# A change to a kernel

A Trainium2 kernel in raw Bass. Each change is traced through the code before it is run; then its result is given, and at the end why.

## The inputs

From the reference program:

~~~python
D_MODEL = 1024
BATCH = 1
SEQ = 512
DEPTH = 1
DEC_BATCH = 8
DEC_SEQ = 1
PAST_LEN = 2048
PAGE_SIZE = 128
MLA_HEADS = 8
MLA_NOPE = 64
MLA_ROPE = 32
MLA_V = 64
MLA_Q_RANK = 384
MLA_KV_RANK = 256
MLA_ROW = MLA_KV_RANK + MLA_ROPE
DSA_HEADS = 8
DSA_KV_HEADS = 2
DSA_HEAD_DIM = 64
DSA_GROUP = DSA_HEADS // DSA_KV_HEADS
IDX_HEADS = 8
IDX_DIM = 64
TOPK_MAX = 256
D_MIX = MLA_HEADS * MLA_V + DSA_HEADS * DSA_HEAD_DIM
N_BUCKETS = 32
MAX_DISTANCE = 128
ROPE_THETA = 10000.0
D_FF = ((8 * D_MODEL + 3 * 256 - 1) // (3 * 256)) * 256
Q_BLOCK = 128
EPS = 1e-6
IN_SPLITS = (MLA_Q_RANK, MLA_KV_RANK, MLA_ROPE,
             DSA_HEADS * DSA_HEAD_DIM, DSA_KV_HEADS * DSA_HEAD_DIM, DSA_KV_HEADS * DSA_HEAD_DIM,
             IDX_HEADS * IDX_DIM, IDX_DIM, IDX_HEADS)
D_IN = sum(IN_SPLITS)
MLA_SCALE = (MLA_NOPE + MLA_ROPE) ** -0.5
DSA_SCALE = DSA_HEAD_DIM ** -0.5
IDX_SCALE = (IDX_DIM * IDX_HEADS) ** -0.5
kernel_name = 'hymba_mla_dsa_adaln_decode_step'
~~~

The reference program's inputs, by name, type and shape:

~~~text
x_prompt: float32 [1, 512, 1024]
x_sample: float32 [8, 1, 1024]
c_prompt: float32 [1, 1024]
c_sample: float32 [8, 1024]
cache_mla: float32 [1, 160, 128, 288]
cache_kv: float32 [1, 160, 128, 2, 2, 64]
cache_idx: float32 [1, 160, 128, 64]
page_table: int32 [8, 16]
rel_bias: float32 [32, 8]
w_ada: float32 [1, 1024, 6144]
b_ada: float32 [1, 6144]
g_norm_mix: float32 [1, 1024]
g_norm_ffn: float32 [1, 1024]
w_in: float32 [1, 1024, 2024]
g_q_lat: float32 [1, 384]
w_uq: float32 [1, 384, 8, 96]
g_kv_lat: float32 [1, 256]
w_ukv: float32 [1, 256, 8, 128]
g_mla_q_nope: float32 [1, 64]
g_mla_q_rope: float32 [1, 32]
g_mla_k_nope: float32 [1, 64]
g_mla_k_rope: float32 [1, 32]
g_dsa_q: float32 [1, 64]
g_dsa_k: float32 [1, 64]
g_out: float32 [1, 1024]
w_out: float32 [1, 1024, 1024]
w_ffn_in: float32 [1, 1024, 5632]
w_ffn_out: float32 [1, 2816, 1024]
~~~

## The kernel

This version passes the check below. Parts that the changes do not touch are left out, as marked.

~~~python
from contextlib import ExitStack
import numpy as np
import concourse.bass as bass
from concourse import mybir
F32 = mybir.dt.float32
F32R = mybir.dt.float32r
I32 = mybir.dt.int32
ALU = mybir.AluOpType
ACT = mybir.ActivationFunctionType
AXX = mybir.AxisListType.X
RMAX = bass.bass_isa.ReduceOp.max
RADD = bass.bass_isa.ReduceOp.add
D, SEQ, NB, PAST, PAGE = 1024, 512, 8, 2048, 128
NPG = PAST // PAGE
H, NOPE, ROPE, VD = 8, 64, 32, 64
QK = NOPE + ROPE
QR, KVR = 384, 256
ROW = KVR + ROPE
HD, IDX = 64, 64
TOPK_P, TOPK_S = min(256, SEQ // 4), min(256, (PAST + 1) // 4)
# ... lines 21 to 23 left out
T = SEQ + NB
HT = T // 2
KD = D // 128
KF = DFF // 128
MLA_SCALE = float(QK) ** -0.5
DSA_SCALE = float(HD) ** -0.5
IDX_SCALE = float(IDX * 8) ** -0.5
NEG = -1e30
TAKEN = -3e38
C_KV, C_KR, C_Q, C_K, C_V, C_QI, C_KI, C_WI = 384, 640, 672, 1184, 1312, 1440, 1952, 2016
G_MIX, G_FFN, G_OUT, G_QL, G_KVL, G_Q, G_KN, G_KR, G_DQ, G_DK, N_GAIN = 0, 8, 16, 24, 27, 29, 30, 30, 31, 32, 33
# ... lines 35 to 63 left out
    near = bucket(255 - np.arange(384))
    far = bucket(PAST - np.arange(PAST + 1))
    onehot = (np.concatenate([near, far])[None, :] == np.arange(NBUCK)[:, None]).astype(f)
    cext = np.zeros((128, 512), f)
# ... lines 68 to 89 left out
def build(nc, a, o):
    U = units()
    stack = ExitStack()
    with stack as ctx:
        place = {}
        def sb(name, shape, dt=F32):
            place[name] = (nc.sbuf_base + 31) // 32 * 32
            return ctx.enter_context(nc.sbuf_tensor(name, shape, dt))
# ... lines 98 to 100 left out
        def sem(name):
            if name not in sems:
                sems[name] = ctx.enter_context(nc.semaphore(name))
            return sems[name]
# ... lines 105 to 107 left out
        r1 = sb("r1", [128, 8320])
        qiz = sb("qiz", [128, 8, T])
        wring = sb("wring", [128, 5632])
        latT = sb("latT", [128, 2, T])
        kT = sb("kT", [128, T])
        vT = sb("vT", [128, T])
# ... lines 114 to 116 left out
        msk = sb("msk", [128, 1152])
# ... lines 118 to 122 left out
        gT = sb("gT", [128, N_GAIN + 48])
        epsc = sb("epsc", [128, 1])
        cext = sb("cext", [128, 512])
        wtok = sb("wtok", [128, 5, 8])
        psA = ctx.enter_context(nc.psum_tensor("psA", [128, 2, 2, 512], F32))
        psV = ctx.enter_context(nc.psum_tensor("psV", [128, 2, 2, 512], F32))
        ident, flip, ones = mats[:, 0, :], mats[:, 1, :], mats[:, 2, :]
        block64, block96, rot96 = mats[:, 3, :], mats[0:QK, 4, 0:QK], mats[0:QK, 5, 0:QK]
        qcat, kcat, qz = wide[:, 0:8, :], wide[:, 8:16, :], wide[:, 16:24, :]
# ... lines 132 to 139 left out
        sqx = r1[:, 0:KD * T].rearrange("p (k t) -> p k t", k=KD)
        sq = r1[:, 0:4 * T].rearrange("p (k t) -> p k t", k=4)
        raw = r1[:, 4 * T:6 * T].rearrange("p (k t) -> p k t", k=2)
        sd = r1[:, 8 * T:10 * T].rearrange("p (k t) -> p k t", k=2)
# ... lines 144 to 148 left out
        grow = r1[:, 7824:7856]
        hsq = [wring[:, x * 768:(x + 1) * 768] for x in range(2)]
# ... lines 151 to 157 stand in the diff
        A_SS = nA; nA += 1
# ... lines 159 to 170 left out
        IQ = [(qt, h) for qt in range(1, 4) for h in range(H)]
        STEP = [("q", t) for t in range(5)] + [("k", t) for t in range(4)]
        V_H = nV; nV += len(STEP)
        A_IQ, A_B = [], []
# ... lines 175 to 180 left out
        V_BIAS = nV; nV += 3
# ... lines 182 to 190 left out
        AT = [(g, qt, h) for g in range(2) for qt in range(4) for h in range(H)]
        A_PT, V_S = nA, nV
# ... lines 193 to 196 left out
        A_KD, V_SD = nA, nV
        nA += 4 * NB; nV += 2
# ... lines 199 to 205 stand in the diff
        nA += PADA; nV += PADV
        A_G, V_U = nA, nV
# ... lines 208 to 213 left out
        sS = r1[:, 3072:4608].rearrange("p (s n) -> p s n", s=3)
        sP = r1[:, 4608:6144].rearrange("p (s n) -> p s n", s=3)
# ... lines 216 to 221 stand in the diff
        by_sample = lambda x: wring[:, x * 136:(x + 1) * 136].rearrange("p (b s) -> p b s", b=NB)
        sct, key_i, key_hi, key_lo, above, equal, before = (by_sample(x) for x in range(7))
        as_int = lambda w: w.bitcast(I32)
        thr, cand, step_up, counts, room = (wring[:, 952 + 8 * x:960 + 8 * x] for x in range(5))
# ... lines 226 to 231 stand in the diff
        w1 = r1[:, 7168:8320]
# ... lines 233 to 237 left out
        small = sb("small", [128, 64])
# ... lines 239 to 246 left out
        ukT = hflat[0:64, 0:2048].rearrange("p (k n) -> p k n", k=2)
# ... lines 248 to 253 stand in the diff
        kx = [psV[:, x, :, 0:260] for x in range(2)]
        lps = [psA[:, x, 0, :] for x in range(2)]
        krps, ropeps, latp = psA[:, 0, 1, :], psA[:, 1, 1, 0:128], psA[:, 1, 1, 0:256]
        sq2 = [wring[:, 3072 + x * 512:3584 + x * 512] for x in range(2)]
        krow, krT, ropeS = wflat[:, 11264:11776], wring[:, 4096:4608], wring[:, 4608:4736]
        heads = lambda w: w.rearrange("p (h d) -> p h d", h=H)
# ... lines 260 to 276 left out
        odT = wflat[:, 10752:10816].rearrange("p (b h) -> p b h", b=NB)
# ... lines 278 to 283 stand in the diff
        yt = hT[:].rearrange("p a t -> p (a t)")[:, 0:2048].rearrange("p (s n) -> p s n", s=2)
# ... lines 285 to 312 left out
        sa = lambda n: psA[:, n % 2]
        sv = lambda n: psV[:, n % 2]
# ... lines 315 to 337 stand in the diff
        lat_turned, lat_high, lat_split, kx_full, kx_squared, kx_dotted, page_sums, ss_ready = (sem(x) for x in (
# ... lines 339 to 352 stand in the diff
        down_w = [sem(f"down_w{s}") for s in range(4)]
        down_used, w_high, w_split, x_high, x_split, a_high, a_split = (sem(x) for x in ("down_used", "w_high", "w_split", "x_high", "x_split", "a_high", "a_split"))
        h_squared, h_summed, h_root, h_ready, tab_loaded, gback_set = (sem(x) for x in ("h_squared", "h_summed", "h_root", "h_ready", "tab_loaded", "gback_set"))
# ... lines 356 to 462 left out
        def sp_tail(sp):
            wo = a["w_out"][0].rearrange("(k p) n -> p k n", p=128)
            wf = a["w_ffn_in"][0].rearrange("(k p) n -> p k n", p=128)
# ... lines 466 to 472 stand in the diff
            load(3, wo, 3 * 128)
# ... lines 474 to 511 left out
        def pe_program(pe):
# ... lines 513 to 752 left out
            for u in range(-1, NA + 2):
# ... lines 754 to 759 left out
                if u % 2 == 1 and 0 < u < NA:
                    pe.wait_ge(cnt_ready, u // 2 + 1)
                    pe.matmul(totals[:, 0:8], ones, counts, start=True, stop=True, skip_group_check=True).then_inc(cnt_total, 1)
                if 1 <= u <= NA:
# ... lines 764 to 782 stand in the diff
            pe.matmul(totals[:, 8:16], ones, ends[:, 0:8], start=True, stop=True, skip_group_check=True)
            pe.matmul(totals[:, 16:24], earlier, ends[:, 8:16], start=True, stop=True, skip_group_check=True).then_inc(cnt_total, 1)
            pe_decode(pe)
            pe_tail(pe)
        def pe_decode(pe):
# ... lines 788 to 815 left out
            def rope_turn(b):
# ... lines 817 to 822 stand in the diff
            def rope_product(b):
                pe.wait_ge(kr_taken, b + 1)
                if b >= 2:
                    pe.wait_ge(lat_out, b - 1)
                for c in range(4):
                    mm = pe.matmul(ropeps[:, c * 32:(c + 1) * 32], krT[:, c * 128:(c + 1) * 128], qrope[:, b, :], start=True, stop=True,
                                   skip_group_check=True)
                mm.then_inc(rope_full, 1)
            def weigh(b):
                pe.wait_ge(pm_ready, b + 1)
                pe.wait_ge(rope_taken, min(b + 2, NB))
                for j in range(NPG + 1):
                    rows = pgs[:, b % 2, j, 0:KVR] if j < NPG else tok[:, 4, 0:KVR]
# ... lines 836 to 845 stand in the diff
                b, j = divmod(m, NPG)
# ... lines 847 to 851 left out
                if j == 3:
# ... lines 853 to 858 stand in the diff
            pe.wait_ge(lat_out, NB)
            for k in range(2):
                for b in range(NB):
                    c = k * 64 + b * 8
                    mm = pe.matmul(sa(n)[:, 0, c:c + 8], olb[:, b, k * 128:(k + 1) * 128], sel[:, 64:72], start=True, stop=True,
                                   skip_group_check=True)
# ... lines 865 to 867 left out
            for h in range(H):
                for k in range(2):
                    mm = pe.matmul(sv(V_OV)[(h % 2) * 64:(h % 2) * 64 + 64, 0, (h // 2) * 8:(h // 2) * 8 + 8],
                                   wukv[:, k, h * 128 + 64:(h + 1) * 128], olT[:, k, :].rearrange("p (b h) -> p h b", b=NB)[:, h, :],
                                   start=(k == 0), stop=(k == 1), skip_group_check=True)
# ... lines 873 to 879 stand in the diff
# ... lines 880 to 919 left out
            for t in range(NB):
# ... lines 921 to 927 left out
                pe.matmul(psV[0:8, par, 1, 0:128], ptb[0:NB, par, NPG, :], tok[0:NB, 4, 416:544], start=False, stop=True,
                          skip_group_check=True).then_inc(d_pv, 1)
# ... lines 930 to 932 left out
            for b in range(NB):
# ... lines 934 to 947 stand in the diff
# ... lines 948 to 962 left out
# ... lines 963 to 969 stand in the diff
# ... lines 970 to 1010 left out
        def act_program(act):
# ... lines 1012 to 1121 left out
            def put_back(x):
                what, t = STEP[x]
# ... lines 1124 to 1130 stand in the diff
                if x < len(STEP):
# ... lines 1132 to 1155 left out
            A(ssnew[:], ssnew[:], ACT.Sqrt, scale=1.0 / NOPE, bias=epsc[0:NB]).then_inc(ssn_root, 1)
            act.wait_ge(idx_acc, len(IQ))
# ... lines 1158 to 1163 stand in the diff
                    g, qt, h = AT[u]
                    W = (qt + 1) * 128
# ... lines 1166 to 1184 stand in the diff
            A = nc.scalar.activation
# ... lines 1186 to 1214 left out
            def exps(b):
                act.wait_ge(shifted, b + 1)
                A(pm[b % 2], pm[b % 2], ACT.Exp, scale=MLA_SCALE).then_inc(p_exp, 1)
# ... lines 1218 to 1225 stand in the diff
            for m in range(G):
                b, j = divmod(m, NPG)
# ... lines 1228 to 1230 left out
                if j == 1:
# ... lines 1232 to 1237 stand in the diff
                        if b + 1 < NB:
# ... lines 1239 to 1254 left out
            for x in range(3):
                act.wait_ge(a_full, A_PD + x + 1)
                dst, rows = (ptd[:, x * 8:x * 8 + 8, :].rearrange("p j r -> p (j r)"), 128) if x < 2 else (ptd[0:NB, 16, :], NB)
                A(dst, sa(A_PD + x)[0:rows, 0, 0:(512 if x < 2 else 64)], ACT.Identity).then_inc(a_free, 1)
            for t, b in enumerate(V_ORDER):
                act.wait_ge(d_pv, t + 1)
                A(od[:, b, :], psV[0:8, t % 2, 1, 0:128], ACT.Identity).then_inc(d_out, 1)
            act.wait_ge(a_full, A_OD + 1)
# ... lines 1263 to 1275 stand in the diff
            act.wait_ge(a_full, A_SS2 + 1)
            A(halves(sd[:, 0, :]), sa(A_SS2)[:, :, 0:HT], ACT.Sqrt, scale=1.0 / D, bias=epsc[:]).then_inc(a_free, 1)
# ... lines 1278 to 1294 left out
        def dve_program(v):
# ... lines 1296 to 1311 left out
            def win_low(n):
# ... lines 1313 to 1320 stand in the diff
                    ada_bias(c - 1)
# ... lines 1322 to 1434 left out
            v.wait_ge(idx_acc, len(IQ))
# ... lines 1436 to 1443 stand in the diff
                v.tensor_copy(toep[:, j * 1024:(j + 1) * 1024], sv(n).rearrange("p b n -> p (b n)")).then_inc(v_free, 1)
# ... lines 1445 to 1457 left out
            for p0, c in ((0, 0), (64, 8)):
                for odd in range(2):
                    v.tensor_copy(w1v[p0:p0 + 64, :, c + odd:c + 8:2],
                                  qiz[odd * 64:odd * 64 + 64, odd:8:2, SEQ:T].rearrange("p h b -> p b h")).then_inc(w1_ready, 1)
# ... lines 1462 to 1467 stand in the diff
            v.wait_ge(v_full, V_WC + 1)
# ... lines 1469 to 1492 left out
            v.wait_ge(a_free, A_AQ + 1)
# ... lines 1494 to 1499 stand in the diff
            v.tensor_scalar(small[:, 41:42], small[:, 8:9], 0.0, None, ALU.mult).then_inc(irel_ready, 1)
            v.wait_ge(v_full, V_ISW + 1)
            v.tensor_copy(sct[:, :, 0:NPG].rearrange("p b (x two) -> p x b two", two=2),
# ... lines 1503 to 1516 stand in the diff
                link(v.tensor_scalar(as_int(key_i), as_int(sct), 31, -2 ** 31, ALU.arith_shift_right, ALU.bitwise_or))
                link(v.tensor_tensor(as_int(key_i), as_int(sct), as_int(key_i), ALU.bitwise_xor))
                link(v.tensor_scalar(as_int(above), as_int(key_i), 16, 0xFFFF, ALU.arith_shift_right, ALU.bitwise_and))
# ... lines 1520 to 1526 stand in the diff
                    link(v.tensor_scalar(cand, thr, bit, None, ALU.add))
                    link(v.tensor_tensor(above, keys, over(cand), ALU.is_ge))
                    v.tensor_reduce(counts, above, AXX, ALU.add).then_inc(cnt_ready, 1)
                    yield
                    v.wait_ge(cnt_total, k + 1)
                    link(v.tensor_scalar(step_up, totals[:, 0:8], TOPK_S - 0.5, bit, ALU.is_gt, ALU.mult))
                    link(v.tensor_tensor(thr, thr, step_up, ALU.add))
                    if k == 15:
                        link(v.tensor_tensor(above, key_hi, over(thr), ALU.is_gt))
                        link(v.tensor_tensor(equal, key_hi, over(thr), ALU.is_equal))
                        link(v.scalar_tensor_tensor(key_lo, key_lo, 1.0, equal, ALU.add, ALU.mult))
                        link(v.scalar_tensor_tensor(key_lo, above, 65537.0, key_lo, ALU.mult, ALU.add))
                        link(v.tensor_scalar(key_lo, key_lo, -1.0, None, ALU.add))
                        link(v.memset(thr, 0.0))
                    yield
                link(v.tensor_tensor(above, key_lo, over(thr), ALU.is_gt))
                link(v.tensor_tensor(equal, key_lo, over(thr), ALU.is_equal))
                v.tensor_reduce(ends[:, 0:8], above, AXX, ALU.add)
                v.tensor_reduce(ends[:, 8:16], equal, AXX, ALU.add).then_inc(cnt_ready, 1)
                v.wait_ge(cnt_total, STEPS + 1)
                link(v.tensor_copy(room, totals[:, 8:16]))
                v.tensor_tensor(room, room, totals[:, 16:24], ALU.add).then_inc(totals_read, 1)
                v.wait_ge(totals_read, 1)
                link(v.memset(before[:, :, 0:1], 0.0))
                for s in range(NPG):
                    link(v.tensor_tensor(before[:, :, s + 1:s + 2], before[:, :, s:s + 1], equal[:, :, s:s + 1], ALU.add))
                link(v.tensor_scalar(room, room, -1.0, float(TOPK_S), ALU.mult, ALU.add))
                link(v.tensor_tensor(before, before, over(room), ALU.is_lt))
# ... lines 1555 to 1594 stand in the diff
            dve_tail(v, link)
        def dve_decode(v, link):
# ... lines 1597 to 1621 left out
            def shift(b):
                v.wait_ge(gmax, b + 1)
                v.tensor_tensor(pm[b % 2], sfull[b % 2], hstat[:, 1, :].unsqueeze(1).broadcast_to([128, NPG + 1, 8]), ALU.subtract).then_inc(shifted, 1)
# ... lines 1625 to 1635 stand in the diff
                ins = v.memset(sfull[x][:, NPG, :], NEG)
            ins.then_inc(neg_set, 1)
            low_part(0)
            for m in range(G):
# ... lines 1640 to 1646 left out
                if b >= 1:
# ... lines 1648 to 1653 stand in the diff
            v.tensor_copy(mixT[:, 0:4, SEQ:T], sv(V_OV)[:, 0, 0:32].rearrange("p (k b) -> p k b", k=4)).then_inc(v_free, 1)
# ... lines 1655 to 1664 left out
            for x in range(2):
                n = V_SD + x
                v.wait_ge(v_full, n + 1)
# ... lines 1668 to 1681 stand in the diff
            link(v.reciprocal(small[0:64, 12:13], small[0:64, 10:11]))
# ... lines 1683 to 1701 left out
        def split_input(v, n, k):
            v.tensor_copy(xhigh[:, k:k + 4, :], hT[:, k:k + 4, :]).then_inc(x_high, 1)
# ... lines 1704 to 1716 stand in the diff
# ... lines 1717 to 1786 left out
        def pool_program(g):
# ... lines 1788 to 1808 left out
            for b in range(NB):
                if b >= 2:
                    g.wait_ge(a_full, A_IP + 2 * b - 2)
# ... lines 1812 to 1823 stand in the diff
# ... lines 1824 to 1832 left out
            for b in range(NB):
# ... lines 1834 to 1837 left out
# ... lines 1838 to 1843 stand in the diff
            g.wait_ge(lat_pv, NB)
# ... lines 1845 to 1881 left out
~~~

## The check

Each version is built for the chip and then run in the instruction-level simulator with its race detector on. The run must end, and the outputs must be finite and agree with the reference within bounds. A version can fail by a data race, a semaphore race, a deadlock, NaN or inf, wrong values, a read of memory that it has not written, or a refusal by the build. The simulator fills memory that was never written with NaN and refuses most reads of bytes that still belong to an earlier tile.

## Change 1, to the kernel above

~~~diff
--- before.py
+++ after.py
@@ -151,7 +151,7 @@
         htm = [wring[:, 1536 + x * 768:2304 + x * 768] for x in range(3)]
         hss = [wring[:, 3840 + x * 16:3856 + x * 16] for x in range(2)]
         hrt = wring[:, 3872:4128].rearrange("p (h d) -> p h d", h=H)
-        gback = sb("gback", [128, 2])
+        gback = sb("gback", [128, 3])
         halves = lambda ap: ap.rearrange("p (h t) -> p h t", h=2)
         nA = 0
         A_XT = [nA + i for i in range(7)]; nA += 7
@@ -199,7 +199,7 @@
         V_SN = nV; nV += 1
         A_PD = nA; nA += 3
         A_OD = nA; nA += 1
-        A_MIX = nA; nA += 2
+        A_MIX = nA; nA += 1
         V_OUT = nV; nV += 8
         A_SS2 = nA; nA += 1
         PADA, PADV = nA % 2, nV % 2
@@ -216,6 +216,10 @@
         sPT = r1[:, 6144:7680].rearrange("p (s n) -> p s n", s=3)
         ohn, g8, rbias = r1[0:32, 3072:3456], r1[0:8, 3456:3840], r1[0:32, 3840:3848]
         stat = sb("stat", [128, 3, 4])
+        lsum = [vT[:, x * 8:x * 8 + 8] for x in range(2)]
+        rsum, ss8 = vT[:, 16:24], vT[:, 24:32]
+        dump = r1[:, 0:512]
+        comb = [wring[:, 4098 + x * 512:4610 + x * 512] for x in range(2)]
         gated = sb("gated", [128, 2, 8])
         top8 = sb("top8", [128, 8])
         trev, toep = wring[:, 0:2048], wring[:, 2050:4098]
@@ -226,6 +230,7 @@
         ends = wring[:, 992:1008]
         earlier = wring[:, 1008:1136]
         totals = psA[:, 0, 1, :]
+        ptot = [wring[:, 1136 + x * 8:1144 + x * 8] for x in range(2)]
         ip = r1[:, 3848:5896].rearrange("p (s n) -> p s n", s=2)
         kiT = r1[:, 0:1024].rearrange("p (s n) -> p s n", s=2)
         irel = r1[:, 6144:7168]
@@ -248,6 +253,7 @@
         aqraw = hflat[:, 2048:2176]
         ssnew = sb("ssnew", [NB, 8])
         qflat = qiz[:].rearrange("p a t -> p (a t)")
+        otm = [qflat[:, x * 512:(x + 1) * 512] for x in range(8)]
         bm64, s64, ohf = r1[0:64, 0:2049], r1[0:64, 2049:4098], r1[0:32, 2049:4098]
         qs8 = r1[0:NB, 3072:3840]
         pgs = wflat[:, 0:9216].rearrange("p (s j n) -> p s j n", s=2, j=NPG)
@@ -278,6 +284,8 @@
         mask_rows = nc.dram_tensor("mask_rows", [NB, PAST + 1], F32, kind="Internal").ap()
         toepv = toep.rearrange("p (h n) -> p h n", h=H)
         mixT = hT
+        sqs = r1[:, 0:64].rearrange("p (k b) -> p k b", k=8)
+        rms8 = r1[:, 64:80].rearrange("p (g b) -> p g b", g=2)
         bias_rows = nc.dram_tensor("bias_rows", [8, 384], F32, kind="Internal").ap()
         MQ = {1: (0, 256), 2: (256, 640), 3: (640, 1152)}
         actT = wide[:, 0:KF, :]
@@ -315,23 +323,23 @@
         a_full, a_free, v_full, v_free = sem("a_full"), sem("a_free"), sem("v_full"), sem("v_free")
         in_loaded, const_loaded, wres_loaded = sem("in_loaded"), sem("const_loaded"), sem("wres_loaded")
         gain_loaded, sel_loaded = sem("gain_loaded"), sem("sel_loaded")
-        ada_full, ada_part, ada_sum, ada_done, c_zeroed, ada_first = (sem(x) for x in ("ada_full", "ada_part", "ada_sum", "ada_done", "c_zeroed", "ada_first"))
+        ada_full, ada_part, ada_sum, ada_done, c_zeroed = (sem(x) for x in ("ada_full", "ada_part", "ada_sum", "ada_done", "c_zeroed"))
         ada_w = [sem(f"ada_w{s}") for s in range(8)]
         ada_at = [wring[:, 0:2048], wring[:, 2048:4096], wflat[:, 0:2048], wflat[:, 2048:4096], r1[:, 5200:7248],
                   wukv[:].rearrange("p k n -> p (k n)"), wflat[:, 5720:7768], tok[:].rearrange("p a n -> p (a n)")[:, 0:2048]]
         aslot = lambda c: ada_at[c if c < 8 else 6 + c % 2].rearrange("p (k n) -> p k n", k=KD)
         win_w = [sem(f"win_w{s}") for s in range(4)]
-        c_silu, eps_set, amod_done, hT_scaled, hT_done = sem("c_silu"), sem("eps_set"), sem("amod_done"), sem("hT_scaled"), sem("hT_done")
-        zeroed, norm_done, rope_done, dve_chain, act_chain = sem("zeroed"), sem("norm_done"), sem("rope_done"), sem("dve_chain"), sem("act_chain")
+        c_silu, eps_set, hT_scaled, hT_done = sem("c_silu"), sem("eps_set"), sem("hT_scaled"), sem("hT_done")
+        zeroed, norm_done, rope_done, dve_chain = sem("zeroed"), sem("norm_done"), sem("rope_done"), sem("dve_chain")
         kr_spread, tokens_stored = sem("kr_spread"), sem("tokens_stored")
         sq_written = sem("sq_written")
-        idx_acc, bias_loaded, bias_out, trev_loaded, toep_done = sem("idx_acc"), sem("bias_loaded"), sem("bias_out"), sem("trev_loaded"), sem("toep_done")
-        mask_done, stats_ready, exp_done, p_ready, pv_done, o_free = (sem(x) for x in ("mask_done", "stats_ready", "exp_done", "p_ready", "pv_done", "o_free"))
-        mixed, sq2_written, x_new, h2_scaled, h2_done = (sem(x) for x in ("mixed", "sq2_written", "x_new", "h2_scaled", "h2_done"))
+        idx_acc, bias_loaded, bias_out, trev_loaded = sem("idx_acc"), sem("bias_loaded"), sem("bias_out"), sem("trev_loaded")
+        stats_ready, exp_done, pv_done, o_free = (sem(x) for x in ("stats_ready", "exp_done", "pv_done", "o_free"))
+        sq2_written, x_new, h2_scaled, h2_done = (sem(x) for x in ("sq2_written", "x_new", "h2_scaled", "h2_done"))
         y_stored = [sem(f"y_stored{s}") for s in range(2)]
         ptab_loaded, qs_gained, w1_ready, irel_ready, wz_ready, pn_ready = (sem(x) for x in (
             "ptab_loaded", "qs_gained", "w1_ready", "irel_ready", "wz_ready", "pn_ready"))
-        far_loaded, mask_out, mask_back, top_done, bm_ready = (sem(x) for x in ("far_loaded", "mask_out", "mask_back", "top_done", "bm_ready"))
+        far_loaded, mask_out, mask_back, top_done = (sem(x) for x in ("far_loaded", "mask_out", "mask_back", "top_done"))
         idx_pages = [sem(f"idx_pages{x}") for x in range(2)]
         mla_pages = [sem(f"mla_pages{x}") for x in range(2)]
         kv_rows = [sem(f"kv_rows{x}") for x in range(3)]
@@ -339,14 +347,18 @@
             "lat_turned", "lat_high", "lat_split", "kx_full", "kx_squared", "kx_dotted", "page_sums", "ss_ready"))
         kr_packed, kr_turned, kr_taken, rope_full, rope_taken, rope_read = (sem(x) for x in (
             "kr_packed", "kr_turned", "kr_taken", "rope_full", "rope_taken", "rope_read"))
-        aq_rounded, aq_done, qrope_zero, qrope_done, tab_high, tab_done, tab_q, ssn_ready, ssn_root = (sem(x) for x in (
-            "aq_rounded", "aq_done", "qrope_zero", "qrope_done", "tab_high", "tab_done", "tab_q", "ssn_ready", "ssn_root"))
+        aq_done, qrope_zero, qrope_done, tab_high, tab_done, tab_q, ssn_ready, ssn_root = (sem(x) for x in (
+            "aq_done", "qrope_zero", "qrope_done", "tab_high", "tab_done", "tab_q", "ssn_ready", "ssn_root"))
         smax, gmax, shifted, p_exp, psum_ready, gsum, pm_ready = (sem(x) for x in ("smax", "gmax", "shifted", "p_exp", "psum_ready", "gsum", "pm_ready"))
         lat_pv, lat_out, s64_ready, p64_exp, p64_ready, ptb_ready, d_pv, d_out = (sem(x) for x in (
             "lat_pv", "lat_out", "s64_ready", "p64_exp", "p64_ready", "ptb_ready", "d_pv", "d_out"))
         rows_ready = sem("rows_ready")
         new_score, new_in, cnt_ready, cnt_total = (sem(x) for x in ("new_score", "new_in", "cnt_ready", "cnt_total"))
         totals_read = sem("totals_read")
+        mask_cut, comb_ready, o_scaled, o_squared = (sem(x) for x in (
+            "mask_cut", "comb_ready", "o_scaled", "o_squared"))
+        mix_root, mix_rec, mix_scaled, mix_turned, mix_taken, l_free = (sem(x) for x in (
+            "mix_root", "mix_rec", "mix_scaled", "mix_turned", "mix_taken", "l_free"))
         STEPS = 32
         mix_s, neg_set, new_sums = sem("mix_s"), sem("neg_set"), sem("new_sums")
         tail_w = [sem(f"tail_w{s}") for s in range(4)]
@@ -466,7 +478,7 @@
             wd = a["w_ffn_out"][0].rearrange("(k p) n -> p k n", p=128)
             def load(s, src, col):
                 sp.dma_start(pieces(wraw[s]), src[:, :, bass.ds(col, 128)]).then_inc(tail_w[s], 16)
-            sp.wait_ge(p_ready, len(AT))
+            sp.wait_ge(lat_pv, NB)
             for s in range(3):
                 load(s, wo, s * 128)
             sp.wait_ge(v_full, V_SD + 2)
@@ -764,19 +776,19 @@
                     g, qt, h = AT[u - 1]
                     n = A_PT + u - 1
                     pe.wait_ge(a_free, n - 1)
-                    pe.wait_ge(p_ready, u)
+                    pe.wait_ge(exp_done, u)
                     for kt in range(qt + 1):
                         mm = pe.transpose(sa(n)[:, 0, kt * 128:(kt + 1) * 128], sP[:, (u - 1) % 3, kt * 128:(kt + 1) * 128], ident)
                     mm.then_inc(a_full, 1)
                 if u >= 2:
                     g, qt, h = AT[u - 2]
-                    pair, p0 = (u - 2) // 2, (h % 2) * 64
+                    group = (u - 2) // 8
                     pe.wait_ge(a_free, A_PT + u - 1)
-                    if pair >= 2 and h % 2 == 0:
-                        pe.wait_ge(o_free, pair - 1)
+                    if group >= 2 and h == 0:
+                        pe.wait_ge(o_free, group - 1)
                     for kt in range(qt + 1):
                         vv = vm[:, kt, h * 64:(h + 1) * 64] if g == 0 else tok[:, kt, 416 + (h // 4) * 64:480 + (h // 4) * 64]
-                        mm = pe.matmul(psV[p0:p0 + 64, pair % 2, 1, 0:128], vv, sPT[:, (u - 2) % 3, kt * 128:(kt + 1) * 128],
+                        mm = pe.matmul(psV[:, group % 2, 1, h * 64:(h + 1) * 64], sPT[:, (u - 2) % 3, kt * 128:(kt + 1) * 128], vv,
                                        start=(kt == 0), stop=(kt == qt), skip_group_check=True)
                     mm.then_inc(pv_done, 1)
             pe.wait_ge(cnt_ready, STEPS + 1)
@@ -817,6 +829,7 @@
                 pe.wait_ge(kr_packed, b + 1)
                 if b >= 1:
                     pe.wait_ge(kr_taken, b)
+                    pe.wait_ge(mix_taken, min(2 * b, 8))
                 for c in range(4):
                     mm = pe.transpose(krps[:, c * 128:(c + 1) * 128], krow[:, c * 128:(c + 1) * 128], ident)
                 mm.then_inc(kr_turned, 1)
@@ -836,10 +849,18 @@
                     q = 32 * (j % 4)
                     mm = pe.matmul(latp[q:q + 32], pm32[b % 2][:, j, :], rows, start=(j < 4), stop=(j > NPG - 4), skip_group_check=True)
                 mm.then_inc(lat_pv, 1)
+            def mix_turn(x, b):
+                pe.wait_ge(mix_scaled, x + 1)
+                pe.wait_ge(kr_taken, b + 1)
+                if x >= 1:
+                    pe.wait_ge(mix_taken, x)
+                for c in range(4):
+                    mm = pe.transpose(krps[:, c * 128:(c + 1) * 128], otm[x][:, c * 128:(c + 1) * 128], ident)
+                mm.then_inc(mix_turned, 1)
             pe.wait_ge(totals_read, 1)
             pe.wait_ge(a_free, A_PT + len(AT))
             pe.wait_ge(v_free, V_S + len(AT))
-            pe.wait_ge(o_free, len(AT) // 2)
+            pe.wait_ge(o_free, len(AT) // 8)
             pe.wait_ge(qrope_done, 1)
             turn(0)
             for m in range(G):
@@ -853,6 +874,8 @@
                     rope_product(b)
                 if j == 7 and b >= 1:
                     weigh(b - 1)
+                if b < 4 and j in (9, 13):
+                    mix_turn(2 * b + j // 13, b)
             weigh(NB - 1)
             n = A_OL
             pe.wait_ge(a_free, n - 1)
@@ -873,7 +896,7 @@
             mm.then_inc(v_full, 1)
             pe.wait_ge(far_loaded, 16)
             pe.wait_ge(pn_ready, 2)
-            pe.wait_ge(o_free, len(AT) // 2)
+            pe.wait_ge(o_free, len(AT) // 8)
             for x in range(3):
                 n = V_BF + x
                 pe.wait_ge(v_free, n - 1)
@@ -934,14 +957,13 @@
                 mm = pe.transpose(sa(n)[:, 0, b * 8:b * 8 + 8], od[:, b, :], ident[0:8, 0:8])
             mm.then_inc(a_full, 1)
         def pe_tail(pe):
+            n = A_MIX
+            pe.wait_ge(sq2_written, 1)
+            pe.wait_ge(a_free, n - 1)
             for g in range(2):
-                n = A_MIX + g
-                pe.wait_ge(sq2_written, 4 * g + 4)
-                pe.wait_ge(a_free, n - 1)
-                for hf in range(2):
-                    for k in range(4):
-                        mm = pe.matmul(sa(n)[:, hf, 0:HT], ones, sqx[:, 4 * g + k, hf * HT:(hf + 1) * HT], start=(k == 0), stop=(k == 3))
-                mm.then_inc(a_full, 1)
+                for k in range(4):
+                    mm = pe.matmul(sa(n)[:, 0, g * 8:g * 8 + 8], ones, sqs[:, 4 * g + k, :], start=(k == 0), stop=(k == 3), skip_group_check=True)
+            mm.then_inc(a_full, 1)
             def passes(low, high, src, out, k0=0, nk=KD, last=KD, need=None):
                 for k in range(nk):
                     if need is not None and k % need[1] == 0:
@@ -963,7 +985,7 @@
             out_turn(1)
             n = A_SS2
             pe.wait_ge(a_free, n - 1)
-            pe.wait_ge(sq2_written, 16)
+            pe.wait_ge(sq2_written, 9)
             for hf in range(2):
                 for k in range(KD):
                     mm = pe.matmul(sa(n)[:, hf, 0:HT], ones, sqx[:, k, hf * HT:(hf + 1) * HT], start=(k == 0), stop=(k == KD - 1))
@@ -1124,7 +1146,7 @@
                 n, w, c = A_B[x], (128 if t < 4 else NB), t * 128
                 act.wait_ge(a_full, n + 1)
                 src = sa(n).rearrange("p b (h t) -> p (b h) t", h=4)
-                dst, d, g = (qcat, QK, 0) if what == "q" else (kcat, NOPE, 1)
+                dst, d, g = (qcat, QK, 2 if t < 4 else 0) if what == "q" else (kcat, NOPE, 1)
                 A(dst[0:d, :, c:c + w], src[0:d, :, 0:w], ACT.Identity, scale=gback[0:d, g:g + 1]).then_inc(a_free, 1)
             act.wait_ge(gback_set, 1)
             for x in range(len(STEP) + 2):
@@ -1158,6 +1180,9 @@
             for n in range(16):
                 act.wait_ge(a_full, A_IP + n + 1)
                 A(kiT[:, n % 2, :], sa(A_IP + n)[:, 0, :], ACT.Identity).then_inc(a_free, 1)
+            def square_mix(x):
+                act.wait_ge(o_scaled, x + 1)
+                A(dump, otm[x], ACT.Square, accum_out=ss8[:, x:x + 1]).then_inc(o_squared, 1)
             NA = len(AT)
             for u in range(NA + 2):
                 if u < NA:
@@ -1166,19 +1191,19 @@
                     act.wait_ge(stats_ready, u + 1)
                     if u >= 3:
                         act.wait_ge(a_full, A_PT + u - 2)
-                    A(sP[:, u % 3, 0:W], sS[:, u % 3, 0:W], ACT.Exp, scale=(MLA_SCALE if g == 0 else 1.0),
-                      bias=stat[:, u % 3, 1:2], accum_out=stat[:, u % 3, 2:3]).then_inc(exp_done, 1)
+                    if h == 0 and u >= 16:
+                        act.wait_ge(l_free, u // 8 - 1)
+                    A(sP[:, u % 3, 0:W], sS[:, u % 3, 0:W], ACT.Exp, scale=-1.0,
+                      bias=stat[:, u % 3, 0:1], accum_out=lsum[u // 8 % 2][:, h:h + 1]).then_inc(exp_done, 1)
                 if 1 <= u <= NA:
                     n, W = A_PT + u - 1, (AT[u - 1][1] + 1) * 128
                     act.wait_ge(a_full, n + 1)
                     if u - 1 >= 3:
                         act.wait_ge(pv_done, u - 3)
                     A(sPT[:, (u - 1) % 3, 0:W], sa(n)[:, 0, 0:W], ACT.Identity).then_inc(a_free, 1)
-                if u >= 3 and u % 2 == 1:
-                    g, qt, h = AT[u - 2]
-                    pair = (u - 2) // 2
-                    act.wait_ge(pv_done, u - 1)
-                    A(mixT[:, 4 * g + h // 2, qt * 128:(qt + 1) * 128], psV[:, pair % 2, 1, 0:128], ACT.Identity).then_inc(o_free, 1)
+                if u >= 12 and u % 8 == 4:
+                    square_mix(u // 8 - 1)
+            square_mix(7)
             act_decode(act)
             act_tail(act)
         def act_decode(act):
@@ -1218,8 +1243,12 @@
             def take(b):
                 act.wait_ge(lat_pv, b + 1)
                 A(olb[:, b, :], latp, ACT.Identity).then_inc(lat_out, 1)
+            def scale_mix(x):
+                A(otm[x], otm[x], ACT.Identity, scale=ss8[:, x:x + 1]).then_inc(mix_scaled, 1)
             act.wait_ge(aq_done, 1)
             act.wait_ge(pv_done, len(AT))
+            act.wait_ge(o_squared, 8)
+            A(ss8, ss8, ACT.Sqrt, scale=1.0 / 512, bias=epsc[:]).then_inc(mix_root, 1)
             query_columns(0)
             query_columns(1)
             rounded_up(0)
@@ -1232,6 +1261,10 @@
                     take_rope(b)
                 if j == 3:
                     take_rope_scores(b)
+                if b < 4 and j in (5, 9):
+                    if b == 0 and j == 5:
+                        act.wait_ge(mix_rec, 1)
+                    scale_mix(2 * b + j // 9)
                 if b >= 1:
                     if j == 0:
                         roots(b - 1)
@@ -1263,13 +1296,10 @@
             A(odT.rearrange("p b h -> p (b h)"), sa(A_OD)[:, 0, 0:64], ACT.Identity).then_inc(a_free, 1)
         def act_tail(act):
             A = nc.scalar.activation
-            act.wait_ge(o_free, len(AT) // 2)
             act.wait_ge(mix_s, 1)
-            for k in range(KD):
-                A(sqx[:, k, :], mixT[:, k, :], ACT.Square).then_inc(sq2_written, 1)
-            for g in range(2):
-                act.wait_ge(a_full, A_MIX + g + 1)
-                A(halves(sd[:, g, :]), sa(A_MIX + g)[:, :, 0:HT], ACT.Sqrt, scale=1.0 / 512, bias=epsc[:]).then_inc(a_free, 1)
+            A(sqs, mixT[:, :, SEQ:T], ACT.Square).then_inc(sq2_written, 1)
+            act.wait_ge(a_full, A_MIX + 1)
+            A(rms8, sa(A_MIX)[:, 0, 0:16].rearrange("p (g b) -> p g b", g=2), ACT.Sqrt, scale=1.0 / 512, bias=epsc[:]).then_inc(a_free, 1)
             act.wait_ge(x_new, 8)
             for k in range(KD):
                 A(sqx[:, k, :], xT[:, k, :], ACT.Square).then_inc(sq2_written, 1)
@@ -1313,8 +1343,11 @@
                 v.wait_ge(in_high, n + 1)
                 v.tensor_tensor(winlow[n % 4], winraw[n % 4], winhigh[n % 2].bitcast(F32), ALU.subtract).then_inc(in_split, 1)
             v.wait_ge(a_free, A_XT[6] + 1)
-            v.tensor_copy(gback[0:64, 0:1], gT[0:64, G_Q:G_Q + 1])
-            v.tensor_copy(gback[0:64, 1:2], gT[0:64, G_KN:G_KN + 1]).then_inc(gback_set, 1)
+            v.tensor_copy(gback[0:64, 1:2], gT[0:64, G_KN:G_KN + 1])
+            link(v.tensor_copy(gback[0:64, 0:1], gT[0:64, G_Q:G_Q + 1]))
+            v.tensor_scalar(gT[:, G_DQ:G_DQ + 1], gT[:, G_DQ:G_DQ + 1], -DSA_SCALE, None, ALU.mult)
+            v.tensor_scalar(gback[:, 2:3], gback[:, 0:1], -MLA_SCALE, None, ALU.mult).then_inc(gback_set, 1)
+            v.wait_ge(gback_set, 1)
             for c in range(8):
                 ada_sums(c)
                 if c >= 1:
@@ -1436,8 +1469,23 @@
             for qt in range(1, 4):
                 m1 = MQ[qt][1]
                 link(v.tensor_tensor(msk[:, m1 - 128:m1], msk[:, m1 - 128:m1], cext[:, 384:512], ALU.add))
+            link(v.tensor_scalar(cext[:], cext[:], -1.0, None, ALU.mult))
+            def top_rounds():
+                for qt in range(1, 4):
+                    m0, m1 = MQ[qt]
+                    for r in range(TOPK_P // 8):
+                        link(v.max(top8[:], msk[:, m0:m1]))
+                        link(v.match_replace(msk[:, m0:m1], top8[:], msk[:, m0:m1], TAKEN))
+                        yield
+                    v.tensor_scalar(msk[:, m0:m1], msk[:, m0:m1], TAKEN / 2, -NEG, ALU.is_gt, ALU.mult).then_inc(mask_cut, 1)
+            rounds = top_rounds()
+            def some_rounds(n):
+                for _ in range(n):
+                    next(rounds, None)
+            some_rounds(3)
             v.wait_ge(v_full, V_BIAS + 1)
-            v.tensor_copy(g8, sv(V_BIAS)[0:8, 0, 0:384]).then_inc(v_free, 1)
+            v.tensor_scalar(g8, sv(V_BIAS)[0:8, 0, 0:384], -1.0, None, ALU.mult).then_inc(v_free, 1)
+            some_rounds(6)
             for j in range(2):
                 n = V_BIAS + 1 + j
                 v.wait_ge(v_full, n + 1)
@@ -1462,6 +1510,7 @@
             link(v.tensor_copy(qd[:].rearrange("p (b h) -> p b h", b=NB), qz[:, :, SEQ:T].rearrange("p h b -> p b h")))
             link(v.memset(qdz[:], 0.0))
             v.tensor_copy(qdz[:].rearrange("p (b x) -> p b x", x=72)[:, :, 0:8], qd[:].rearrange("p (b h) -> p b h", b=NB)).then_inc(w1_ready, 1)
+            some_rounds(5)
             v.wait_ge(v_full, V_KN + 1)
             v.tensor_copy(knew, sv(V_KN)[0:NB, 0, :]).then_inc(v_free, 1)
             v.wait_ge(const_loaded, 64)
@@ -1494,6 +1543,7 @@
             v.tensor_tensor(aq[:, 1], aqraw, aq[:, 0].bitcast(F32), ALU.subtract).then_inc(aq_done, 1)
             link(v.tensor_copy(rb64[:].rearrange("p (b h) -> p b h", b=NB), rbias.unsqueeze(1).broadcast_to([NBUCK, NB, 8])))
             v.tensor_scalar(small[:, 40:41], small[:, 8:9], 0.0, None, ALU.mult).then_inc(pn_ready, 1)
+            some_rounds(12)
             v.wait_ge(v_full, V_IS + 1)
             v.tensor_scalar(irel, sv(V_IS).rearrange("p b n -> p (b n)"), 0.0, None, ALU.max).then_inc(v_free, 1)
             v.wait_ge(v_free, V_IS + 1)
@@ -1503,14 +1553,6 @@
                           sv(V_ISW)[:, 0, 0:128].rearrange("p (x b two) -> p x b two", x=8, two=2)).then_inc(v_free, 1)
             v.wait_ge(v_free, V_ISW + 1)
             v.wait_ge(new_in, 16)
-            def top_rounds():
-                for qt in range(1, 4):
-                    m0, m1 = MQ[qt]
-                    for r in range(TOPK_P // 8):
-                        link(v.max(top8[:], msk[:, m0:m1]))
-                        link(v.match_replace(msk[:, m0:m1], top8[:], msk[:, m0:m1], TAKEN))
-                        yield
-                    link(v.tensor_scalar(msk[:, m0:m1], msk[:, m0:m1], TAKEN / 2, NEG, ALU.is_gt, ALU.mult))
             over = lambda w: w.unsqueeze(2).broadcast_to([128, NB, NPG + 1])
             def search():
                 link(v.tensor_scalar(sct, sct, 0.0, None, ALU.add))
@@ -1520,7 +1562,7 @@
                 link(v.tensor_scalar(as_int(equal), as_int(key_i), 0xFFFF, None, ALU.bitwise_and))
                 link(v.tensor_copy(key_hi, as_int(above)))
                 link(v.tensor_copy(key_lo, as_int(equal)))
-                link(v.tensor_scalar(earlier, cext[:, 384:512], -1.0, None, ALU.is_lt))
+                link(v.tensor_scalar(earlier, cext[:, 384:512], 1.0, None, ALU.is_gt))
                 link(v.memset(thr, 0.0))
                 for k in range(STEPS):
                     keys, bit = (key_hi, key_lo)[k // 16], float(2 ** (15 - k % 16))
@@ -1555,40 +1597,34 @@
                 link(v.tensor_tensor(before, before, equal, ALU.mult))
                 link(v.tensor_tensor(before, before, above, ALU.add))
                 v.tensor_scalar(sct, before, 0.5, NEG, ALU.is_lt, ALU.mult).then_inc(top_done, 1)
-            rounds, steps = top_rounds(), search()
+            steps = search()
+            def take_group(x):
+                v.wait_ge(exp_done, 8 * x + 8)
+                link(v.reciprocal(rsum, lsum[x % 2]))
+                v.wait_ge(pv_done, 8 * x + 8)
+                v.tensor_tensor(heads(otm[x]), heads(psV[:, x % 2, 1, :]), rsum.unsqueeze(2).broadcast_to([128, H, 64]), ALU.mult).then_inc(o_free, 1)
+                v.wait_ge(o_free, x + 1)
+                v.tensor_scalar(rsum, rsum, 1.0, None, ALU.mult).then_inc(o_scaled, 1)
             NA = len(AT)
-            for u in range(NA + 1):
-                if u < NA:
-                    g, qt, h = AT[u]
-                    n, W, c = V_S + u, (qt + 1) * 128, u % 3
-                    S = sS[:, c, 0:W]
-                    v.wait_ge(v_full, n + 1)
-                    if u >= 3:
-                        v.wait_ge(exp_done, u - 2)
-                    if g == 0:
-                        v.tensor_tensor_reduce(S, sv(n)[:, 0, 0:W], cext[:, 512 - W:512], 1.0, TAKEN, ALU.add, ALU.max,
-                                               stat[:, c, 0:1]).then_inc(v_free, 1)
-                        v.wait_ge(v_free, n + 1)
-                        v.tensor_scalar(stat[:, c, 1:2], stat[:, c, 0:1], -MLA_SCALE, None, ALU.mult).then_inc(stats_ready, 1)
-                    else:
-                        near = min(W, 256)
-                        if W > near:
-                            link(v.tensor_scalar(S[:, 0:W - near], sv(n)[:, 0, 0:W - near], DSA_SCALE, toepv[:, h, 0:1], ALU.mult, ALU.add))
-                        v.scalar_tensor_tensor(S[:, W - near:W], sv(n)[:, 0, W - near:W], DSA_SCALE, toepv[:, h, 256 - near:256],
-                                               ALU.mult, ALU.add).then_inc(v_free, 1)
-                        v.wait_ge(v_free, n + 1)
-                        mask = cext[:, 384:512] if qt == 0 else msk[:, MQ[qt][0]:MQ[qt][1]]
-                        link(v.tensor_tensor_reduce(S, S, mask, 1.0, TAKEN, ALU.add, ALU.max, stat[:, c, 0:1]))
-                        v.tensor_scalar(stat[:, c, 1:2], stat[:, c, 0:1], -1.0, None, ALU.mult).then_inc(stats_ready, 1)
-                if u >= 1:
-                    c, W = (u - 1) % 3, (AT[u - 1][1] + 1) * 128
-                    v.wait_ge(exp_done, u)
-                    link(v.reciprocal(stat[:, c, 3:4], stat[:, c, 2:3]))
-                    v.tensor_scalar(sP[:, c, 0:W], sP[:, c, 0:W], stat[:, c, 3:4], None, ALU.mult).then_inc(p_ready, 1)
-                for _ in range(2 if u % 2 or u == 0 else 1):
-                    next(rounds, None)
-                if u < NA:
-                    next(steps)
+            for u in range(NA):
+                g, qt, h = AT[u]
+                n, W, c = V_S + u, (qt + 1) * 128, u % 3
+                v.wait_ge(v_full, n + 1)
+                if u >= 3:
+                    v.wait_ge(exp_done, u - 2)
+                if g == 0:
+                    bias = cext[:, 512 - W:512]
+                else:
+                    v.wait_ge(comb_ready, u - NA // 2 + 1)
+                    bias = comb[u % 2][:, 0:W]
+                v.tensor_tensor_reduce(sS[:, c, 0:W], sv(n)[:, 0, 0:W], bias, 1.0, -TAKEN, ALU.add, ALU.min, stat[:, c, 0:1]).then_inc(v_free, 1)
+                v.wait_ge(v_free, n + 1)
+                v.tensor_scalar(stat[:, c, 1:2], stat[:, c, 0:1], 1.0, None, ALU.mult).then_inc(stats_ready, 1)
+                next(rounds, None)
+                if u >= 8 and u % 8 == 3:
+                    take_group(u // 8 - 1)
+                next(steps)
+            take_group(7)
             for _ in steps:
                 pass
             dve_decode(v, link)
@@ -1625,11 +1661,18 @@
             def row_sums(b):
                 v.wait_ge(p_exp, b + 1)
                 v.tensor_reduce(hstat[:, 2, :], pm[b % 2].rearrange("p j h -> p h j"), AXX, ALU.add).then_inc(psum_ready, 1)
+            def mix_take(x):
+                g, qt = divmod(x, 4)
+                v.wait_ge(mix_turned, x + 1)
+                v.tensor_tensor(mixT[:, 4 * g:4 * g + 4, qt * 128:(qt + 1) * 128], krps.rearrange("p (k n) -> p k n", k=4),
+                                gT[:, G_OUT + 4 * g:G_OUT + 4 * g + 4].unsqueeze(2).broadcast_to([128, 4, 128]), ALU.mult).then_inc(mix_taken, 1)
             def normalise(b):
                 v.wait_ge(gsum, b + 1)
                 link(v.reciprocal(hstat[:, 3, :], hstat[:, 3, :]))
                 v.tensor_tensor(pm[b % 2], pm[b % 2], hstat[:, 3, :].unsqueeze(1).broadcast_to([128, NPG + 1, 8]), ALU.mult).then_inc(pm_ready, 1)
             v.wait_ge(pv_done, len(AT))
+            v.wait_ge(mix_root, 1)
+            v.reciprocal(ss8, ss8).then_inc(mix_rec, 1)
             table(0)
             for x in range(2):
                 v.memset(pm32[x][:, :, 8:32], 0.0)
@@ -1648,6 +1691,8 @@
                     for at_j, step in ((1, scores), (3, shift), (4, row_sums), (5, normalise)):
                         if j == at_j:
                             step(b - 1)
+                if b < 4 and j in (10, 14):
+                    mix_take(2 * b + j // 14)
             for step in (scores, shift, row_sums, normalise):
                 step(NB - 1)
             v.wait_ge(v_full, V_OV + 1)
@@ -1668,14 +1713,14 @@
                 for g in range(2):
                     c4 = 2 * x + g
                     ins = v.scalar_tensor_tensor(s64[:, c4 * 512:(c4 + 1) * 512].rearrange("r (j p) -> r j p", j=4),
-                                                 sv(n)[0:64, g, :].rearrange("r (j p) -> r j p", j=4), DSA_SCALE,
+                                                 sv(n)[0:64, g, :].rearrange("r (j p) -> r j p", j=4), -1.0,
                                                  by_slot[:, 4 * c4:4 * c4 + 4, :], ALU.mult, ALU.add)
                 ins.then_inc(v_free, 1)
             v.wait_ge(v_full, V_SN + 1)
             v.tensor_tensor_reduce(small[0:64, 0:8], sv(V_SN)[0:64, 0, 0:8], sel[0:64, 72:80], 1.0, 0.0, ALU.mult, ALU.add,
                                    small[0:64, 8:9]).then_inc(v_free, 1)
             v.wait_ge(v_free, V_SN + 1)
-            link(v.scalar_tensor_tensor(s64[:, PAST:PAST + 1], small[0:64, 8:9], DSA_SCALE, bm64[:, PAST:PAST + 1], ALU.mult, ALU.add))
+            link(v.scalar_tensor_tensor(s64[:, PAST:PAST + 1], small[0:64, 8:9], -1.0, bm64[:, PAST:PAST + 1], ALU.mult, ALU.add))
             link(v.tensor_reduce(small[0:64, 11:12], s64, AXX, ALU.max))
             v.tensor_scalar(small[0:64, 9:10], small[0:64, 11:12], -1.0, None, ALU.mult).then_inc(s64_ready, 1)
             v.wait_ge(p64_exp, 1)
@@ -1704,13 +1749,13 @@
             v.wait_ge(x_high, n + 1)
             v.tensor_tensor(xlow[:, k:k + 4, :], hT[:, k:k + 4, :], xhigh[:, k:k + 4, :].bitcast(F32), ALU.subtract).then_inc(x_split, 1)
         def dve_tail(v, link):
+            v.wait_ge(a_free, A_MIX + 1)
+            link(v.reciprocal(rms8, rms8))
+            hs = mixT[:, :, SEQ:T]
+            link(v.tensor_tensor(hs.rearrange("p (g k) b -> p g k b", g=2), hs.rearrange("p (g k) b -> p g k b", g=2),
+                                 rms8.unsqueeze(2).broadcast_to([128, 2, 4, NB]), ALU.mult))
+            link(v.tensor_tensor(hs, hs, gT[:, G_OUT:G_OUT + 8].unsqueeze(2).broadcast_to([128, 8, NB]), ALU.mult))
             for g in range(2):
-                v.wait_ge(a_free, A_MIX + g + 1)
-                link(v.reciprocal(sd[:, g, :], sd[:, g, :]))
-                for k in range(4 * g, 4 * g + 4):
-                    v.scalar_tensor_tensor(mixT[:, k, :], mixT[:, k, :], gT[:, G_OUT + k:G_OUT + k + 1], sd[:, g, :],
-                                           ALU.mult, ALU.mult).then_inc(mixed, 1)
-                v.wait_ge(mixed, 4 * g + 4)
                 split_input(v, g, 4 * g)
             def add_gated(slot, m, gate, count, s):
                 x = xT[:, bass.ds(m, 1), :].rearrange("p a t -> p (a t)")
@@ -1812,12 +1857,25 @@
                 fetch(ip[:, b % 2, :], "cache_idx", IDX, b, idx_pages[b % 2])
             mla_rows = lambda b: fetch(pgs[:, b % 2].rearrange("p j n -> p (j n)"), "cache_mla", ROW, b, mla_pages[b % 2])
             kv_rows_of = lambda b, s: fetch(kvp[s].rearrange("p j n -> p (j n)"), "cache_kv", 256, b, kv_rows[s])
-            g.wait_ge(v_full, V_S + len(AT) // 2)
+            def combine(x):
+                _, qt, h = AT[len(AT) // 2 + x]
+                W = (qt + 1) * 128
+                near = min(W, 256)
+                c = comb[x % 2]
+                if h == 0 and qt >= 1:
+                    g.wait_ge(mask_cut, qt)
+                if x >= 2:
+                    g.wait_ge(stats_ready, len(AT) // 2 + x - 1)
+                mask = cext[:, 384:512] if qt == 0 else msk[:, MQ[qt][0]:MQ[qt][1]]
+                if W > near:
+                    g.tensor_scalar(c[:, 0:W - near], mask[:, 0:W - near], toepv[:, h, 0:1], None, ALU.add)
+                g.tensor_tensor(c[:, W - near:W], mask[:, W - near:W], toepv[:, h, 256 - near:256], ALU.add).then_inc(comb_ready, 1)
+            g.wait_ge(v_full, V_S + len(AT) // 2 + 1)
             mla_rows(0)
+            for x in range(len(AT) // 2):
+                combine(x)
             g.wait_ge(v_full, V_S + len(AT))
             mla_rows(1)
-            g.wait_ge(pv_done, len(AT))
-            kv_rows_of(0, 0)
             def head_max(b):
                 g.wait_ge(smax, b + 1)
                 g.partition_all_reduce(hstat[:, 1, :], hstat[:, 0, :], 128, RMAX).then_inc(gmax, 1)
@@ -1838,6 +1896,9 @@
                 if 1 <= b + 1 < NB - 1:
                     g.wait_ge(lat_pv, b + 1)
                     mla_rows(b + 2)
+                if b == 4:
+                    g.wait_ge(mix_turned, 8)
+                    kv_rows_of(0, 0)
                 if b == NB - 2:
                     g.wait_ge(lat_pv, b + 1)
                     kv_rows_of(1, 1)
~~~

### Trace

1. Hunks in order.
 - `gback` grows from 2 to 3 columns. `A_MIX` takes one slot instead of two.
 - New views: `lsum`, `rsum`, `ss8` in `vT[:, 0:32]`; `dump` in `r1[:, 0:512]`; `comb` in `wring[:, 4098:5122]`; `ptot`; `otm` over `qiz`; `sqs`, `rms8` in `r1[:, 0:80]`.
 - Semaphores: several old names removed (`p_ready`, `mixed`, others); `mask_cut`, `comb_ready`, `o_scaled`, `o_squared`, `mix_root`, `mix_rec`, `mix_scaled`, `mix_turned`, `mix_taken`, `l_free` added.
 - SP tail waits `lat_pv` instead of `p_ready`.
 - PE attention: transposes wait `exp_done`; PV products become token-major in `psV[:, group % 2, 1, :]`. `mix_turn` goes into decode, and the tail uses one `A_MIX`.
 - ACT: negative exponent with sums into `lsum`, `square_mix`, `scale_mix`, and a shorter tail.
 - DVE: negated `cext`, negated gains, earlier top-k rounds, `take_group`, `mix_take`, new tail.
 - Pool: `combine`, and later page fetches.

2. Signs. For `t < 4` the query is scaled by `gback[:, 2:3]`, which is `gback[:, 0:1]` times `-MLA_SCALE`; token tile 4 keeps column 0, and `exps` still applies `MLA_SCALE`. `G_DQ` is multiplied by `-DSA_SCALE`, and the decode uses (`V_SD`, `V_SN`) change their factor to -1.0. Scores are therefore negated, biases are negated, the reduce is `ALU.min` from `-TAKEN`, and exp(-S + min) equals exp(s - max). `earlier` compares `cext` with `> 1.0` after the negation. The signs agree. The first write of `gback` rows 64 to 127 is in left-out lines.

3. Do the mask rounds finish in time? `TOPK_P` is min(256, 128) = 128, so each query tile has 16 rounds; the cut comes on calls 17, 33 and 49. Before the loop 3 + 6 + 5 + 12 = 26 calls are made, so `mask_cut` reaches 1 there, 2 at u = 6 and 3 at u = 22. Pool first needs 1 at x = 8, which serves u = 40. No stall arises here.

4. Pool and DVE. Pool waits `v_full, V_S + 33`, which PE reaches once the u = 32 score is written. DVE at u = 32 waits `comb_ready` 1, which Pool supplies with no further need from DVE. For x >= 2, `stats_ready` of 32 + x - 1 means that the score at index 32 + x - 2 has used the slot. `comb` sits at 4098 and up, `toep` ends at 4098, and 5122 is below 5632. The operands are SBUF, legal for Pool. When two instructions write `c`, the second carries the increment; the Trainium skill's TensorE page calls GPSIMD strict FIFO per Q7 core, so full completion of the second covers the first. This closes.

5. PV banks. Group x uses bank 1 of `psV[:, x % 2]` while scores use bank 0 of each pair. Each head has its own 64 columns, 8 * 64 = 512 fp32, one bank. A later head's `start` clears the written bits of the bank, but earlier heads have already stopped; the Trainium skill's PSUM page says that only bits are cleared and data stays. PE waits `o_free, group - 1` at h = 0 from group 2, and `take_group(x)` waits `pv_done` 8x + 8. The read of a finished bank is ordered.

6. The score loop, first trips on DVE.
 - At u = 0 to 2 there is no `exp_done` wait; from u = 3 it waits `exp_done, u - 2`.
 - At u = 11 `take_group(0)` waits `exp_done` 8 and `pv_done` 8. PE issues the PV product of index 7 at its u = 9, after ACT's copy of that probability tile. Nothing there needs DVE beyond u = 9.
 - `take_group(0)` increments `dve_chain` or whatever `link` uses, then `.then_inc(o_free, 1)`, then `.then_inc(o_scaled, 1)`. ACT's `square_mix(0)` at u = 12 waits `o_scaled` 1, which holds.

7. Who protects `lsum` against reuse? Group 2 writes `lsum[0]`, the slot of group 0. The guard is in the ACT loop:
 `if h == 0 and u >= 16:` then `act.wait_ge(l_free, u // 8 - 1)`.
 `AT` is ordered by g, qt, h with H = 8, so u = 16 is (0, 2, 0); h is 0 and the value is 16 // 8 - 1 = 1. Which instruction raises `l_free`? The natural one is the reader of `lsum`: `link(v.reciprocal(rsum, lsum[x % 2]))`. It increments only through `link`, which takes no semaphore argument. The other instructions of `take_group` name `o_free` and `o_scaled`. Across every added line the name `l_free` occurs twice: in its definition and in this wait. It does not exist in the old version's printed definitions, and left-out lines are untouched by the change, so no unchanged line can be raising the newly introduced name.

8. Following the wait. ACT reaches u = 16 with `l_free` = 0 and needs 1. Everything it needs before is satisfied by step 6, so it gets that far unless it stops earlier. It then never issues the exp of index 16. `exp_done` stays at 16. DVE at u = 19 needs `exp_done` 17 and also calls `take_group(1)` only afterwards; it stops. PE at u = 17 waits `exp_done` 17 for the transpose of index 16 and stops. Pool waits `v_full, V_S + 33`, which PE never reaches. No engine left running can raise `l_free`, on any schedule.

9. Remaining places.
 - `dump` at `r1[:, 0:512]` overlaps `bm64` at `r1[0:64, 0:2049]`. `square_mix(7)` waits only `o_scaled` 8; whether the write of `bm64` is ordered after that Square rests on left-out lines. It lies past u = 63 and so past the stop.
 - `vT` reuse for `lsum` rests on left-out last reads of `vT`.
 - The decode handshake `mix_scaled` → `mix_turned` → `mix_taken` has matching increments: at b = 0 the turns come at j = 9 and 13, the takes at j = 10 and 14, and `rope_turn(b)` asks for min(2b, 8) takes.
 - `mix_root` and `mix_rec` pair up: ACT's Sqrt, DVE's reciprocal, then ACT's scaling.

10. Weighing. The missing increment of `l_free` is certain and is met at ACT's u = 16, within prefill attention. The `dump` question is only possible and would come later. The steps before u = 16 show no printed ordering fault. The forecast is that ACT waits on a semaphore nobody raises, PE, DVE and Pool stop behind it, and the run does not end.

Verdict before the run: it deadlocks (chance of passing: 3 in 100).

### Result

The version deadlocked.

~~~text
DeadlockException: Deadlock detected!
simulate(): machine quiescent with 25 timeline(s) still parked — deadlock:
  The program has branches, so an instruction said to be still to come may never run.
  Core 0: ACT is stuck at I-7774 (Activation, kernel.py:1196): l_free (Sem220) is 0 and must be >= 1. Nothing found on this core adds to it.
  Core 0: DVE is stuck at I-9839 (EventSemaphore, just before kernel.py:1620): v_full (Sem102) is 37 and must be >= 38. PE I-2298 (Matmult, kernel.py:771) would add 1, but comes 5 instructions after I-2291, where PE is stuck; 68 more instruc
~~~

## Trying a fix

Steps 7 and 8 found it: the wait at kernel.py:1196 needs `l_free` 1 and has 0. The repair must raise it once per group after `lsum` is read; the reciprocal in `take_group` is that read, and DVE must still await it.

~~~diff
--- before.py
+++ after.py
@@ -1601,5 +1601,6 @@
             def take_group(x):
                 v.wait_ge(exp_done, 8 * x + 8)
-                link(v.reciprocal(rsum, lsum[x % 2]))
+                v.reciprocal(rsum, lsum[x % 2]).then_inc(l_free, 1)
+                v.wait_ge(l_free, x + 1)
                 v.wait_ge(pv_done, 8 * x + 8)
                 v.tensor_tensor(heads(otm[x]), heads(psV[:, x % 2, 1, :]), rsum.unsqueeze(2).broadcast_to([128, H, 64]), ALU.mult).then_inc(o_free, 1)
~~~

Group x raises `l_free` to x + 1 at DVE's u = 8x + 11, and ACT needs that value at u = 8x + 16, so no cycle forms. DVE's own wait replaces the one in `link` before `rsum` is used. Increments come from one engine in order, so no semaphore race is added. The remaining risk lies past the old stop: `dump` against the write of `bm64`, resting on left-out lines. Chance of passing: 84 in 100.

The patched version passed the check.

The run confirms that the missing increment was the whole deadlock and, in the simulator, that the risk named past it raises no fault; it does not test each hunk alone, nor was the patched version run on a chip. It is a cure and gives up no part of the change. The forecast's "Group x raises `l_free` to x + 1 at DVE's u = 8x + 11" holds for x up to 6; `take_group(7)` follows the loop. ACT's matching need ends at x = 5.

## Why change 1 failed

The rule is that a wait must have a value which increments reach without themselves standing behind that wait; it comes from the code and the message. Before the change the sums lay in `stat[:, u % 3, 2:3]`, and `p_ready`, which DVE raised after reading the sum, had to rise before PE's transpose, whose `a_full` ACT awaited ahead of reusing the slot.

A chip would hang too (not run): the Trainium skill's page on debugging hangs names unsatisfiable semaphore waits.

The trace in hindsight. Steps 7 and 8 decide it and hold.

Step 8 gives DVE's need at u = 19 as `exp_done` 17, which is true. The loop waits on `v_full` first, though, and the message shows DVE there. That this is u = 19 is likely; `V_S` and PE's score lines are left out.

The guard also turns out to repeat an order already present: the exp of index 8x + 16 waits for `stats_ready` 8x + 17, which DVE raises after `take_group(x)`. The patched line satisfies the wait without holding ACT further.

Step 9's `dump` and `vT` questions rest on left-out lines. The patched version keeps both views, and its pass reports no race there in the simulator. Step 7's claim about untouched lines is inferred from the name being new, and the message bears it out.

To carry over. When a change adds a semaphore to guard reuse of a buffer, find the `then_inc` on the buffer's reader, or on an instruction ordered after that reader, as well as the `wait_ge` ahead of its writer, and check that the increments can reach each value waited for.
